# A change to a kernel

A Trainium2 kernel in Tile. Each change is traced through the code before it is run; then its result is given, and at the end why.

## The inputs

From the reference program:

~~~python
D_MODEL = 1024
BATCH = 1
SEQ = 1024
DEPTH = 1
PLE_DIM = 256
D_FF = 2816
EPS = 1e-6
GLA_HEADS = 4
GLA_DK = 128
GLA_DV = 256
GLA_LOWRANK = 16
GLA_TAU = 16.0
GLA_CHUNK = 64
DSA_HEADS = 8
DSA_LATENT = 128
IDX_HEADS = 8
IDX_DIM = 64
TOPK_MAX = 256
Q_BLOCK = 128
REL_BUCKETS = 32
REL_MAX_DIST = 128
IN_SIZES = (
    GLA_HEADS * GLA_DK,
    GLA_HEADS * GLA_DK,
    GLA_HEADS * GLA_DV,
    GLA_HEADS * GLA_DV,
    GLA_LOWRANK,
    DSA_HEADS * DSA_LATENT,
    DSA_LATENT,
    IDX_HEADS * IDX_DIM,
    IDX_DIM,
    IDX_HEADS,
    2 * D_MODEL,
)
D_IN = sum(IN_SIZES)
kernel_name = "gla_dsa_parallel_hybrid_macaron"
_drawn_inputs = setup_inputs
def setup_inputs(seed: int = 0) -> dict:
    key = jax.random.key(seed)
    ks = jax.random.split(key, 24)
    L, D, F = DEPTH, D_MODEL, D_FF
    def dense(k, shape, fan_in):
        return jax.random.normal(k, shape, jnp.float32) * (fan_in ** -0.5)
    def gain(k, shape):
        return 1.0 + 0.05 * jax.random.normal(k, shape, jnp.float32)
    return {
        "x": jax.random.normal(ks[0], (BATCH, SEQ, D), jnp.float32),
        "p": jax.random.normal(ks[1], (DEPTH, BATCH, SEQ, PLE_DIM), jnp.float32),
        "ffn1_norm": gain(ks[2], (L, D)),
        "ffn1_w_in": dense(ks[3], (L, D, 2 * F), D),
        "ffn1_w_out": dense(ks[4], (L, F, D), F),
        "mix_norm": gain(ks[5], (L, D)),
        "mix_w_in": dense(ks[6], (L, D, D_IN), D),
        "gla_alpha_w": dense(ks[7], (L, GLA_LOWRANK, GLA_HEADS * GLA_DK), GLA_LOWRANK),
        "gla_alpha_b": 0.1 * jax.random.normal(ks[8], (L, GLA_HEADS * GLA_DK), jnp.float32),
        "gla_out_norm": gain(ks[9], (L, GLA_HEADS * GLA_DV)),
        "gla_w_out": dense(ks[10], (L, GLA_HEADS * GLA_DV, D), GLA_HEADS * GLA_DV),
        "ckv_norm": gain(ks[11], (L, DSA_LATENT)),
        "dsa_w_out": dense(ks[12], (L, DSA_HEADS * DSA_LATENT, D), DSA_HEADS * DSA_LATENT),
        "rel_bias": 0.5 * jax.random.normal(ks[13], (REL_BUCKETS, DSA_HEADS), jnp.float32),
        "mix_w_out": dense(ks[14], (L, D, D), D),
        "ffn2_norm": gain(ks[15], (L, D)),
        "ffn2_w_in": dense(ks[16], (L, D, 2 * F), D),
        "ffn2_w_out": dense(ks[17], (L, F, D), F),
        "ple_norm": gain(ks[18], (L, D)),
        "ple_w_gate": dense(ks[19], (L, D, D), D),
        "ple_w_proj": dense(ks[20], (L, PLE_DIM, D), PLE_DIM),
        "final_norm": gain(ks[21], (D,)),
    }
def setup_inputs(seed=0):
    import zlib
    import numpy as np
    out = dict(_drawn_inputs(seed))
    spreads = {}
    factors = {'gla_alpha_b': 4.714,
     'gla_out_norm': 11.206,
     'ckv_norm': 8.0,
     'ffn2_norm': 3.299,
     'ple_norm': 55.328}
    for name, (base, spread) in spreads.items():
        noise = np.random.default_rng([zlib.crc32(name.encode()), seed]).standard_normal(out[name].shape)
        drawn = base * np.exp(spread * noise) if base else spread * noise
        out[name] = __import__('jax').numpy.asarray(drawn.astype(out[name].dtype))
    for name, factor in factors.items():
        out[name] = (out[name] * factor).astype(out[name].dtype)
    return out
~~~

## The kernel

This version passes the check below. Parts that the changes do not touch are left out, as marked.

~~~python
import collections
import math
from contextlib import ExitStack
import numpy as np
import concourse.bass as bass
import concourse.tile as tile
from concourse import mybir
F32 = mybir.dt.float32
FR = mybir.dt.float32r
U8 = mybir.dt.uint8
I32 = mybir.dt.int32
AF = mybir.ActivationFunctionType
ALU = mybir.AluOpType
AX = mybir.AxisListType
NOSYNC = mybir.DependencyInfo(mybir.DependencyClass.NoSync, mybir.DependencyReason.DATA)
PSUM = bass.MemoryType.PSUM
DRAM = bass.MemoryType.DRAM
P = 128
T = 1024
KD = 8
NF = 22
KP = KD // 2
FP = NF // 2
WINDOWS = ((0, 4), (4, 8), (8, 11))
ORDER = (0, 1, 2, 3, 4, 5, 6, 7)
AHEAD = 4
EPS = 1e-6
TOPK_PACE = 7.0
LAT_SHARE = 0.99
H = 4
LEVELS = (1, 2, 4, 8, 16, 32, 64)
AH = 8
SCALE = 128.0 ** -0.5
LOW31 = 2 ** 31 - 1
TINY = 2.0 ** -126
SIGNED = 6
TOPK_ROUND = 5.0
FUTURE = -2.0e38
NEG = -1.0e30
SEVEN = (1, 5, 6, 3, 7, 2, 4)
BLOCKS = ((1, 1), (1, 2), (2, 1), (2, 2))
BANK = {1: 0, 6: 0, 7: 0, 4: 0, 5: 1, 3: 1, 2: 2}
G1, GM, G2, GP, GF, GO = (8 * i for i in range(6))
GAB, GCK, NG = 48, 52, 53
MISC, IQ, DKV, GQ, GK, GV, DQ, GR, GT = 0, 1, 5, 6, 10, 14, 22, 30, 38
def F(ap):
    return ap.bitcast(F32)
class Layer:
    def __init__(self, tc, a):
        self.tc, self.nc, self.a = tc, tc.nc, a
        self.pe = None
        self.te, self.ve, self.ac, self.pl = (_InOrder(tc, getattr(tc.nc, e)) for e in ("tensor", "vector", "scalar", "gpsimd"))
    def pool(self, name, bufs=1, side=None, space=None):
        kw = {}
        if space is not None:
            kw["space"] = space
        if space is not DRAM:
            kw["reuse_waits"] = "tile"
        if side is not None:
            kw["side"] = side
        cm = self.tc.tile_pool(name=name, bufs=bufs, **kw)
        return cm
    def unit(self, pool, tag, name, dtype=F32, bufs=None, shape=(P, T)):
        kw = {} if bufs is None else {"bufs": bufs}
        return pool.tile(list(shape), dtype, tag=tag, name=name, **kw)
    def banks(self, **tags):
        if self.pe is not None:
            self.pe.close()
        self.pe = ExitStack()
        self.pp = self.pe.enter_context(self.pool("ps" + "".join(tags), space=PSUM))
        self.tags = tags
        self.turn = {"d": 0, "s": 0}
    def psum(self, shape, dtype, tag=None, name=None):
        if tag in self.tags:
            return self.pp.tile(shape, dtype, tag=tag, name=name, bufs=self.tags[tag])
        more = {"d": "e", "s": "t"}[tag]
        own = {"d": 2, "s": 1}[tag]
        n = own + self.tags.get(more, 0)
        i = self.turn[tag]
        self.turn[tag] = (i + 1) % n
        if i < own:
            return self.pg.tile(shape, dtype, tag=tag, name=name, bufs=own)
        return self.pp.tile(shape, dtype, tag=more, name=name, bufs=self.tags[more])
    def raw(self, src, kt, small=None):
        if small is not None:
            raw = small.tile([P, kt * P], F32, tag="m", name="wr")
        else:
            raw = self.wp.tile([P, kt * P], F32, tag="wr", name="wr", bufs=4)
        self.nc.sync.dma_start(raw, src)
        return raw
    def weight(self, src, kt, small=None, ac=None, eng=None, raw=None):
        nc = self.nc
        if raw is None:
            raw = self.raw(src, kt, small)
        if small is not None:
            wh, wl = (small.tile([P, kt * P], FR, tag="m", name=n) for n in ("wh", "wl"))
        else:
            wh, wl = (self.wp.tile([P, kt * P], FR, tag="w", name=n, bufs=5) for n in ("wh", "wl"))
        (ac or nc.scalar).activation(wh, raw, AF.Copy)
        (eng or self.weng).tensor_tensor(wl, raw, F(wh), op=ALU.subtract)
        return wh, wl
    def dense(self, src, kt, xs, w=None, halves=(0, 1), te=None, mid=None, order=None):
        te = te or self.nc.tensor
        wh, wl = w or self.weight(src, kt)
        ps = {h: self.psum([P, 512], F32, tag="d", name="pd") for h in halves}
        for i, k in enumerate(order or range(kt)):
            self.column(te, ps, (wh, wl), k, xs[k], i == 0, i == kt - 1)
            if mid is not None and i == kt - 3:
                next(mid, None)
        return [(slice(h * 512, h * 512 + 512), ps[h]) for h in halves]
    def column(self, te, ps, w, k, x, first, last):
        (wh, wl), (xh, xl) = w, x
        ks = slice(k * P, (k + 1) * P)
        for ww, moving in ((wh, (xh, xl)), (wl, (xh,))):
            for h in ps:
                for v in moving:
                    te.matmul(ps[h], ww[:, ks], v[:, h * 512:h * 512 + 512],
                              start=first and ww is wh and v is xh, stop=last and ww is wl)
    def split(self, src, pool, tag, gain=None, ac=None, eng=None):
        ac, eng = ac or self.nc.scalar, eng or self.nc.vector
        xh = pool.tile([P, T], FR, tag=tag, name="xh")
        xl = pool.tile([P, T], FR, tag=tag, name="xl")
        if gain is None:
            ac.activation(xh, src, AF.Copy)
            eng.tensor_tensor(xl, src, F(xh), op=ALU.subtract)
        else:
            g = self.gains[:, gain:gain + 1]
            ac.activation(xh, src, AF.Copy, scale=g)
            eng.scalar_tensor_tensor(xl, src, g, F(xh), op0=ALU.mult, op1=ALU.subtract)
        return xh, xl
    def rfactor(self, ss, n, out, direct=True, c0=0, c1=8):
        for _ in self.rsteps(ss, n, out, self.nc.tensor, direct, c0, c1):
            pass
    def rsteps(self, ss, n, out, te, direct=True, c0=0, c1=8):
        nc = self.nc
        nb = c1 - c0
        r = self.rp.tile([P, 8], F32, tag="r8", name="r8", bufs=2)[:, :nb]
# ... lines 138 to 155 left out
        rt = self.rp.tile([P, P], F32, tag="rt", name="rt", bufs=1)
        nc.vector.tensor_copy(rt[:nb, :], pt[:nb, :P])
        row = self.dr.tile([nb, P], F32, name="d_r")
        nc.sync.dma_start(row, rt[:nb, :])
        w = row[:, :]
        nc.sync.dma_start(out[:, c0 * P:c1 * P], bass.AP(w.tensor, w.offset, [[0, P], [1, nb * P]]))
    def products(self, a, w, plain):
        jobs = [_Job(a[w + "i"][f], KP, f < plain) for f in range(NF)]
        for wi, (k0, k1) in enumerate(WINDOWS):
            jobs += [_Job(a[f"{w}o{wi}"][n], k1 - k0) for n in range(KP)]
        return jobs
    def start(self, jobs):
        self.jobs = jobs
        self.loaded, self.ready, self.todo = 0, [], collections.defaultdict(list)
        self.next = (0, 0)
        self.load7()
    def load7(self):
        if self.loaded < len(self.jobs):
            j = self.jobs[self.loaded]
            self.loaded += 1
            for r, row in enumerate(((2, 1), (1, 1))):
                t = self.wp.tile([P, 1024], F32, tag="wr", name="wr", bufs=4)
                self.nc.sync.dma_start(t[:, :2 * j.n], j.src[r])
                for c in range(2):
                    j.blk[row[0], c + 1] = t[:, c * j.n:(c + 1) * j.n]
            j.w = {1: j.blk[1, 1], 2: j.blk[1, 2], 4: j.blk[2, 2], 7: j.blk[2, 1]}
    def sums7(self, job, step, eng=None):
        if job >= len(self.jobs):
            return
        j = self.jobs[job]
        p, x, y, op = (
            (5, (2, 1), (2, 2), ALU.add), (6, 5, (1, 1), ALU.subtract),
            (3, (1, 2), 6, ALU.subtract), (7, (1, 1), (2, 1), ALU.subtract))[step]
        x, y = (j.blk[v] if isinstance(v, tuple) else j.w[v] for v in (x, y))
        if p != 7:
            j.w[p] = self.wsp.tile([P, 512], F32, tag="ws", name="ws")[:, :j.n]
        (eng or self.pl).tensor_tensor(j.w[p], x, y, op=op)
    def headrest(self, src, n):
        w = self.wp.tile([P, 2, 512], FR, tag="w", name="w", bufs=5)
        self.ac.activation(w[:, 0, :n], src, AF.Copy)
        self.ve.tensor_tensor(w[:, 1, :n], src, F(w[:, 0, :n]), op=ALU.subtract)
        return w
    def split7(self):
        job, q = self.next
        if job < len(self.jobs):
            j = self.jobs[job]
            self.ready.append(self.headrest(j.blk[BLOCKS[q]] if j.plain else j.w[SEVEN[q]], j.n))
            self.next = (job, q + 1) if q < (3 if j.plain else 6) else (job + 1, 0)
    def seven(self, job):
        j, ps = self.jobs[job], {}
        for q, p in enumerate(SEVEN):
            at = BANK[p]
            new = at not in ps
            if new:
                ps[at] = self.psum([P, 512], F32, tag="d", name="pd")
            w = self.ready.pop(0)
            for i in range(j.n // P):
                x = j.ops[p][i]
                for ww, half in ((0, 0), (0, 1), (1, 0)):
                    self.te.matmul(ps[at], w[:, ww, i * P:(i + 1) * P], x[:, half * 512:half * 512 + 512],
                                   start=new and i == 0 and ww == 0 and half == 0,
                                   stop=(i + 1) * P == j.n and ww == 1, skip_group_check=True)
            j.done(p, ps[at])
            self.split7()
            if q < 4:
                self.sums7(job + 1, q, self.ve if job in self.crowded else None)
            if q == 3:
                self.load7()
            for f in self.todo.pop((job, q), []):
                f()
            yield q
    def later(self, job, q, f):
        self.todo[job + q // 7, q % 7].append(f)
    def head(self, src, pool, tag, gain=None):
        o = pool.tile([P, T], FR, tag=tag, name="xo")
        if gain is None:
            self.ac.activation(o[:, :512], src, AF.Copy)
        else:
            self.ac.activation(o[:, :512], src, AF.Copy, scale=gain)
        return o
    def rest(self, o, src, gain=None):
        if gain is None:
            self.ve.tensor_tensor(o[:, 512:], src, F(o[:, :512]), op=ALU.subtract)
        else:
            self.ve.scalar_tensor_tensor(o[:, 512:], src, gain, F(o[:, :512]), op0=ALU.mult, op1=ALU.subtract)
    def part(self, src, pool, tag):
        o = self.head(src, pool, tag)
        self.rest(o, src)
        return o
    def ffn(self, x, square, R, rs, gain2, d, keep, pool, hp, xa, follow, beside=None):
        nc = self.nc
        plain = sum(j.plain for j in self.jobs)
        lo, hi = slice(0, 512), slice(512, 1024)
        self.crowded = (NF - 1, NF)
        place = x.place
        def m(name="m"):
            return pool.tile([P, 512], F32, tag="m", name=name)
        if plain:
            for _ in range(4):
                self.split7()
            for j in range(KD):
                x.tile(j)
            for j in range(KD):
                square(j, x.hs[j])
            self.split7()
            self.split7()
            self.load7()
            x.sums(5)
# ... lines 264 to 268 left out
        H = [None] * KD
        hid, ts, sp = d["hid"], d["ts"], d["sp"]
        def source(p, j):
            t, h = {1: (hid[2 * j], lo), 2: (hid[2 * j + 1], lo), 3: (hid[2 * j + 1], hi), 5: (ts[2 * j], lo),
                    4: (ts[2 * j], hi), 6: (ts[2 * j + 1], lo), 7: (ts[2 * j + 1], hi)}[p]
            return t[:, h]
        def feed(wi):
# ... lines 276 to 278 left out
            def ask():
                while todo and len(asked) < 6:
                    p, i = todo.pop(0)
                    t = None
                    if wi or p not in (5, 6):
                        t = m("b")
                        nc.sync.dma_start(t, source(p, k0 + i))
                    asked.append((t, p, i))
            ask()
            yield 0
            for c in range(n):
                ask()
                t, p, i = asked.pop(0)
                if t is None:
                    pl, tag = place(p)
                    ops[wi][p][i] = o = pl.tile([P, T], FR, tag=tag, name="xo")
# ... lines 295 to 298 left out
        def bring(n):
            for j in (2 * n, 2 * n + 1):
                H[j] = hp.tile([P, T], F32, tag="h", name="hr")
                nc.sync.dma_start(H[j], (keep or self.a["xT"])[j])
        us = {}
        def sums(f):
            b1, b2 = us.pop(f - 1), us.pop(f)
            def apart(p, src):
                if f < 2 * WINDOWS[0][1]:
                    xh, xl = (pool.tile([P, 512], FR, tag="m", name="m") for _ in range(2))
                    self.ac.activation(xh, src, AF.Copy)
                    self.ve.tensor_tensor(xl, src, F(xh), op=ALU.subtract)
                    for h, t in ((lo, xh), (hi, xl)):
                        nc.sync.dma_start(sp[f - 1 + p - 5][:, h], F(t))
            ta, tb = (hp.tile([P, T], F32, tag="h", name="ts") for _ in range(2))
            self.later(f + 1, 2, lambda: (
                self.ve.tensor_tensor(ta[:, lo], b1[:, hi], b1[:, lo], op=ALU.subtract),
                self.pl.tensor_tensor(tb[:, hi], b2[:, hi], b1[:, hi], op=ALU.subtract)))
            self.later(f + 1, 4, lambda: self.ve.tensor_tensor(tb[:, lo], b2[:, hi], ta[:, lo], op=ALU.subtract))
            self.later(f + 1, 5, lambda: (
                self.pl.tensor_tensor(ta[:, hi], b2[:, lo], tb[:, lo], op=ALU.subtract),
                nc.sync.dma_start(ts[f - 1], ta), nc.sync.dma_start(ts[f], tb)))
            self.later(f + 1, 3, lambda: apart(5, ta[:, lo]))
            self.later(f + 1, 5, lambda: apart(6, tb[:, lo]))
        def hidden(f):
            g = pool.tile([P, T], F32, tag="t", name="g")
            u = us[f] = hp.tile([P, T], F32, tag="h", name="u")
            tt = self.ve.tensor_tensor
            def times_r(t, h):
                (self.ve if f in self.crowded else self.pl).tensor_tensor(t, t, R[:, h], op=ALU.mult)
            def final(A):
                self.ve.scalar_tensor_tensor(u[:, lo], A, 0.5, g[:, lo], op0=ALU.mult, op1=ALU.mult)
                nc.sync.dma_start(hid[f], u)
                if f % 2:
                    sums(f)
            def done(p, ps):
                if p in (1, 5, 6):
                    t, h = {1: (g, lo), 5: (u, hi), 6: (g, hi)}[p]
                    self.ac.activation(t[:, h], ps, AF.Copy)
                elif p == 7:
                    tt(u[:, hi], u[:, hi], ps, op=ALU.add)
                    self.ac.activation(g[:, hi], g[:, hi], AF.Silu)
                    times_r(g[:, hi], hi)
                elif p == 4:
                    self.ve.scalar_tensor_tensor(u[:, hi], u[:, hi], 0.5, g[:, hi], op0=ALU.mult, op1=ALU.mult)
                    self.ac.activation(g[:, lo], g[:, lo], AF.Silu)
                    times_r(g[:, lo], lo)
                    self.later(f + 1, 1, lambda: final(ps))
                else:
                    h = lo if p == 2 else hi
                    tt(g[:, h], g[:, h], ps, op=ALU.add)
                    tt(g[:, h], g[:, h], R[:, h], op=ALU.mult)
            return done
        def added(n, begin):
            def done(p, ps):
                i, h = {1: (0, lo), 5: (1, hi), 6: (0, hi), 3: (0, hi), 7: (1, hi), 2: (0, lo), 4: (1, lo)}[p]
                if begin and p == 1:
                    for x in (2 * n, 2 * n + 1):
                        H[x] = hp.tile([P, T], F32, tag="h", name="hr")
                t = H[2 * n + i][:, h]
                if begin and p in (1, 5, 6, 4):
                    self.ac.activation(t, ps, AF.Copy)
                else:
                    self.ve.tensor_tensor(t, t, ps, op=ALU.add)
            return done
        def late(x, h):
            t = m()
            nc.sync.dma_start(t, (keep or self.a["xT"])[x][:, h])
            self.later(NF + 2, 2 * x + (h is hi), lambda: self.ve.tensor_tensor(H[x][:, h], H[x][:, h], t, op=ALU.add))
        for f in range(plain, NF):
            self.jobs[f].ops = x.xs
        for wi in range(len(WINDOWS)):
            for n in range(KP):
                j = self.jobs[NF + wi * KP + n]
                j.ops, j.done = ops[wi], added(n, wi == 0 and n == 0)
        pps, ws = [], []
        def matmuls(f, kp, i, a, h, first, last):
            w, o, ps = ws[f][2 * a + i], x.alone[2 * kp + i, h], pps[f][a, h]
            ks = slice(kp * P, (kp + 1) * P)
            for ww, v in ((0, 0), (0, 512), (1, 0)):
                self.te.matmul(ps, w[:, ww, ks], o[:, v:v + 512], start=first and ww == 0 and v == 0,
                               stop=last and ww == 1)
        def evacuate(f):
            g = pool.tile([P, T], F32, tag="t", name="g")
            u = us[f] = (pool.tile([P, T], F32, tag="t", name="u") if f + 1 < plain else
                         hp.tile([P, T], F32, tag="h", name="u"))
            for a, t in enumerate((g, u)):
                for h in (lo, hi):
                    self.ve.tensor_tensor(t[:, h], pps[f][a, h.start], R[:, h], op=ALU.mult)
            self.ac.activation(g, g, AF.Silu)
            self.ve.scalar_tensor_tensor(u, u, 0.5, g, op0=ALU.mult, op1=ALU.mult)
            nc.sync.dma_start(hid[f], u)
            if f % 2:
                sums(f)
        if plain:
            pps.append({(a, h): self.psum([P, 512], F32, tag="d", name="pd") for a in range(2) for h in (0, 512)})
            ws.append([self.ready.pop(0) for _ in BLOCKS])
            for kp in range(KP):
                for a, i in ((a, i) for a in range(2) for i in range(2)) if kp == KP - 1 else \
                        ((a, i) for i in range(2) for a in range(2)):
                    for h in (0, 512):
                        matmuls(0, kp, i, a, h, kp == 0 and i == 0, kp == KP - 1 and i == 1)
            pps.append({})
            ws.append([self.ready.pop(0) for _ in BLOCKS])
            for a, h in ((0, 0), (0, 512), (1, 0), (1, 512)):
                if (a, h) == (1, 0):
                    next(rs, None)
                elif (a, h) == (0, 512):
                    next(rs)
                    x.sums(6)
                elif (a, h) == (1, 512):
                    evacuate(0)
                pps[1][a, h] = self.psum([P, 512], F32, tag="d", name="pd")
                for kp in range(KP):
                    for i in range(2):
                        matmuls(1, kp, i, a, h, kp == 0 and i == 0, kp == KP - 1 and i == 1)
            self.sums7(plain, 0, self.ve)
            self.split7()
            self.sums7(plain, 1, self.ve)
            self.sums7(plain, 2, self.ve)
            self.split7()
            self.split7()
            x.sums(7)
            self.sums7(plain, 3, self.ve)
            self.split7()
            self.later(plain, 1, lambda: evacuate(1))
        else:
            for q in (1, 2):
                self.later(plain, q, lambda: next(rs, None))
        self.later(plain, 0, lambda: x.sums(4))
        for q in (1, 2):
            self.later(plain, q, lambda q=q: x.rests(4, (2 * q - 2, 2 * q - 1)))
        feeds, made, turn = None, 0, 0
        follow, raws, xn = list(follow), [], None
        for job in range(plain, len(self.jobs)):
            if job < NF:
                self.jobs[job].done = hidden(job)
            out = job - NF
            last = job == len(self.jobs) - 1
            if out + 1 in (0, KP, 2 * KP):
                wi = (out + 1) // KP
                made, turn = 0, 0
                total, freed = 7 * (WINDOWS[wi][1] - WINDOWS[wi][0]), self.jobs[job].n // P
            if out == 2 * KP:
                square, Rn, rsn = self.squares(pool)
                xn = [None] * KD
            def take(*js):
                for j in js:
                    xn[j] = self.split(H[j], xa, "x", gain2 + j, self.ac, self.ve)
            for q in self.seven(job):
                if feeds is not None and out + 1 not in (-1, KP - 1, 2 * KP - 1):
                    turn += 1
                    while made < min(total, -(-total * turn // 13), freed * turn):
                        made = next(feeds)
                    if made == total:
                        feeds = None
                if out + 2 in (0, KP, 2 * KP) and q == 5:
                    feeds = feed((out + 2) // KP)
                    next(feeds)
                if 0 <= out < KP - 1 and q == 2:
                    bring(out + 1)
                if out == 1 and q in (3, 5):
                    for h in (lo, hi):
                        late(q // 4, h)
                if out > 2 * KP and q in (2, 4):
                    j = 2 * (out - 2 * KP - 1) + (q == 4)
                    square(j, H[j])
                    if j < 2:
                        take(j)
                if last:
                    if q < len(follow):
                        raws.append(self.raw(follow[q], KD))
# ... lines 471 to 478 left out
    def squares(self, tpool):
        ss = self.unit(self.rp, "ss", "ss", bufs=1)
        R = self.unit(self.rp, "R", "R", bufs=1)
        def square(j, h, tpool=tpool):
            if j == 0:
                self.ac.activation(ss, h, AF.Square)
            else:
                sq = self.unit(tpool, "t", "sq")
                self.ac.activation(sq, h, AF.Square)
                self.ve.tensor_tensor(ss, ss, sq, op=ALU.add)
        return square, R, self.rsteps(ss, T, R, self.te)
    def run(self):
# ... lines 491 to 498 left out
        for nm, n in (("h", 8), ("q", 4), ("k", 4), ("v", 8), ("sgr", 8), ("dq", 8), ("gate", 16),
                      ("og", 16), ("od", 16), ("hid", NF), ("h2", KD)):
            d[nm] = [dr.tile([P, T], F32, name=f"d_{nm}{i}") for i in range(n)]
        d["sp"] = [dr.tile([P, T], F32, name=f"d_sp{i}") for i in range(2 * KP)]
        d["ts"] = [dr.tile([P, T], F32, name=f"d_ts{i}") for i in range(NF)]
        d["dkv"] = dr.tile([P, T], F32, name="d_dkv")
        d["bias"] = dr.tile([P, AH, 256], F32, name="d_bias")
        d["rel"] = dr.tile([AH, 384], F32, name="d_rel")
# ... lines 507 to 510 left out
        xp = ex.enter_context(self.pool("x", bufs=16, side="right"))
        ef = ExitStack()
        hp = _Tagged(ef.enter_context(self.pool("h1")), {"h": 8})
        fp = self.wsp = _Tagged(ef.enter_context(self.pool("f1")), {"xb": 12, "t": 3, "m": 7, "ws": 3})
        self.gains = cp.tile([P, NG], F32, name="gains")
        nc.sync.dma_start(self.gains, a["gains"])
        self.first = []
# ... lines 518 to 524 left out
        self.ident = cp.tile([P, P], F32, name="ident")
        nc.sync.dma_start(self.ident, a["consts"][:, 0:128])
        self.ones = cp.tile([P, P], F32, name="ones")
        nc.vector.memset(self.ones, 1.0)
        self.mhalf = cp.tile([P, 16], F32, name="mhalf")
        nc.vector.memset(self.mhalf, -0.5)
        x = _Operands(self, hs, G1, True, lambda p: (xp, "x") if p < 5 else (fp, "xb"))
        hs, xs, R, rs = self.ffn(x, *self.squares(fp), GM, d, None, fp, hp, xp, (a["wm"][MISC], a["wm"][IQ]))
        for j in range(KD):
            nc.sync.dma_start(d["h"][j], hs[j])
# ... lines 535 to 539 left out
        mv = em.enter_context(self.pool("mv"))
        self.mixer_in(xs, (R, rs), d, mk, mv)
        self.banks(qk=3, pv=1, t=1)
        ea = ExitStack()
        at = ea.enter_context(self.pool("at"))
        gates = self.project([(GT + i, d["gate"][i], AF.Sigmoid) for i in range(16)], xs, R, mv)
        self.weave(self.latent(d, mk, at), gates, LAT_SHARE)
        ea.close()
# ... lines 548 to 552 left out
        ex = ExitStack()
        xp = ex.enter_context(self.pool("x2", bufs=16, side="right"))
        ey = ExitStack()
        yp = ey.enter_context(self.pool("y", bufs=16))
        hp = _Tagged(ey.enter_context(self.pool("h2")), {"h": 8})
        em = ExitStack()
        mg = _Tagged(em.enter_context(self.pool("mg")), {"t": 3})
        hs = [None] * KD
        fp = None
        x = _Operands(self, hs, G2, False, lambda p: (yp, "x") if p in (1, 2, 3, 5) else (fp, "xb"))
        square, R, rs = self.squares(mg)
        last = self.mixer_out(d, mg, xp, yp, hp, x, square)
        em.close()
        ex.close()
        ef = ExitStack()
        fp = self.wsp = _Tagged(ef.enter_context(self.pool("f2")), {"xb": 12, "t": 3, "m": 7, "ws": 3})
        self.start(self.products(a, "w2", 0))
        self.load7()
        self.sums7(0, 0, self.ve)
        self.split7()
        self.sums7(0, 1, self.ve)
        self.split7()
        x.sums(6, range(3))
        self.sums7(0, 2, self.ve)
        self.split7()
        x.sums(7, range(3))
        last()
        square(KD - 1, hs[KD - 1], fp)
        x.sums(6, (3,))
        x.tile(KD - 1)
        self.sums7(0, 3, self.ve)
        self.split7()
        x.sums(7, (3,))
        pxs = []
        def embedding():
            for j in range(2):
                pj = self.unit(fp, "t", "pj")
                nc.sync.dma_start(pj, a["pT"][j])
                pxs.append(self.split(pj, fp, "xb"))
        hs, xs, R, rs = self.ffn(x, square, R, rs, GP, d, d["h2"], fp, hp, yp, (a["wpg"][0], a["wpg"][1]), embedding)
        ss = self.unit(fp, "xb", "ss")
        Rf = self.unit(fp, "xb", "Rf")
        for half in range(2):
            cs = slice(half * 512, half * 512 + 512)
            def gate(n):
                return self.dense(a["wpg"][n], KD, xs, halves=(half,))[0][1]
            def proj(n, te=None):
                return self.dense(None, 2, pxs, w=self.weight(a["wpp"][n], 2, fp), halves=(half,), te=te)[0][1]
            done = []
            if half == 0:
                ws = [self.first.pop(0) for _ in range(2)]
                pgs = [{0: self.psum([P, 512], F32, tag="d", name="pd")} for _ in ws]
                for i, k in enumerate(ORDER[:6]):
                    self.column(self.te, pgs[0], ws[0], k, xs[k], i == 0, False)
                pps = [proj(0, self.te)]
                for i, k in enumerate(ORDER[:6]):
                    self.column(self.te, pgs[1], ws[1], k, xs[k], i == 0, False)
                pps.append(proj(1, self.te))
                for n in range(2):
                    for k in ORDER[6:]:
                        self.column(self.te, pgs[n], ws[n], k, xs[k], False, k == ORDER[-1])
                next(rs)
                pps.append(proj(2, self.te))
                pgs.append({0: self.dense(a["wpg"][2], KD, xs, halves=(0,), te=self.te, mid=rs)[0][1]})
                done = [(pp, pg[0]) for pp, pg in zip(pps, pgs)]
            for n in range(KD):
                pg, pp = done.pop(0)[::-1] if done else (gate(n), proj(n))
                t = self.unit(fp, "t", "t1")
                g, y = t[:, :512], t[:, 512:]
# ... lines 622 to 641 left out
        es.close()
    def weave(self, first, second, share):
        c1 = c2 = 0.0
        while True:
# ... lines 646 to 655 left out
        for _ in second:
            pass
    def mixer_in(self, xs, R, d, mk, mv):
        nc, a = self.nc, self.a
        wm = a["wm"]
        R, rs = R
        cm = mk.tile([P, P], F32, name="cm")
        nc.sync.dma_start(cm, a["consts"][:, 256:384])
        self.m1 = mk.tile([P, 256], F32, name="m1")
# ... lines 665 to 669 left out
        def proj(i, **kw):
            return self.dense(wm[i], KD, xs, **kw)
        first = [proj(MISC, te=self.te, w=self.first.pop(0), order=ORDER)]
        next(rs)
        first.append(proj(IQ, te=self.te, w=self.first.pop(0), mid=rs))
        self.weng = nc.vector
        self.misc = misc = mi.tile([P, T], F32, name="misc")
        for hs, pm in first[0]:
            nc.vector.tensor_tensor(misc[:, hs], pm, R[:, hs], op=ALU.mult)
        zero = mv.tile([P, T], F32, tag="ev", name="zero", bufs=2)
        nc.vector.memset(zero, 0.0)
        kst = mx.tile([P, T], FR, name="kst")
        kz0 = mx.tile([P, T], FR, name="kz0")
        kz1 = mx.tile([P, T], FR, name="kz1")
        klo = mx.tile([P, T], FR, tag="rl", name="klo", bufs=2)
# ... lines 685 to 692 left out
        iw = mx.tile([P, 8, 8], F32, name="iw")
        sc = [None, None] + [mk.tile([P, (b + 1) * P], F32, name=f"sc{b}") for b in range(2, 8)]
        self.sc = sc
        def index_query(n):
            q = mv.tile([P, T], F32, tag="ev", name="iq", bufs=2)
            for hs, pq in proj(IQ + n) if n else first[1]:
                nc.vector.tensor_tensor(q[:, hs], pq, R[:, hs], op=ALU.mult)
            qh = [mx.tile([P, T], FR, tag="qh", name="qh", bufs=4) for _ in range(2)]
            ql = mx.tile([P, T], FR, tag="ql", name="ql", bufs=2)
# ... lines 702 to 708 left out
        def index_score(n, qh, ql):
            for b in range(2, 8):
                nk = (b + 1) * P
                bs = slice(b * P, (b + 1) * P)
                for i in range(2):
# ... lines 714 to 722 left out
                    r = mx.tile([P, T], F32, tag="rl", name="relu", bufs=2)
# ... lines 724 to 741 left out
        dkv = mv.tile([P, T], F32, tag="ev", name="dkv", bufs=2)
# ... lines 743 to 757 left out
        for t, _ in enumerate(self.project(todo, xs, R, mv)):
# ... lines 759 to 766 left out
        for _ in rounds:
            pass
        eg.close()
    def topk(self, sc, cm, mv):
# ... lines 771 to 773 left out
        def small(name, dtype=F32):
            return mv.tile([P, 6], dtype, name=f"k_{name}")
# ... lines 776 to 778 left out
        junk = [mv.tile([P, T], U8, name=f"k_junk{i}") for i in range(2)]
# ... lines 780 to 786 left out
        ve = _InOrder(self.tc, nc.vector)
# ... lines 788 to 800 left out
        def update(bit, signed):
            c = slice(SIGNED - 2, 6) if signed else slice(0, SIGNED - 2)
            ve.tensor_tensor(t[:, c], s[:, c], thr[:, c], op=ALU.is_ge)
            ve.tensor_scalar(inc[:, c], t[:, c], -2.0 ** 31 if bit == 31 else 2.0 ** bit, None, op0=ALU.mult)
            ve.tensor_tensor(key[:, c], key[:, c], inc[:, c], op=ALU.bitwise_or)
            if bit == 31:
                ve.tensor_scalar(flip[:, c], key[:, c], 31, None, op0=ALU.arith_shift_right)
                ve.tensor_scalar(flip[:, c], flip[:, c], LOW31, None, op0=ALU.bitwise_xor)
                ve.tensor_scalar(flip[:, c], flip[:, c], LOW31 if signed else -2 ** 31, None,
                                 op0=ALU.bitwise_and if signed else ALU.bitwise_or)
# ... lines 811 to 846 left out
        for b in bl:
            n, c = (b + 1) * P, slice(b - 2, b - 1)
            le = junk[:, :n]
            eq, cum = (mv.tile([P, T], F32, tag="ev", name=nm, bufs=2)[:, :n] for nm in ("eq", "cum"))
# ... lines 851 to 858 left out
    def project(self, todo, xs, R, mv):
        nc = self.nc
        for w, dst, kind in todo:
            z = mv.tile([P, T], F32, tag="ev", name="z", bufs=2)
# ... lines 863 to 871 left out
    def gla(self, d, gp):
        nc, a = self.nc, self.a
        c8 = "p (c t) -> p c t"
        lm = gp.tile([P, len(LEVELS), 64], U8, name="lm")
        lf = gp.tile([P, len(LEVELS) * 64], F32, tag="A", name="lf", bufs=1)
        nc.sync.dma_start(lf, a["consts"][:, 1024:])
        nc.vector.tensor_copy(lm, lf.rearrange("p (l t) -> p l t", t=64))
        aw = gp.tile([P, H * P], F32, name="aw")
        nc.sync.dma_start(aw, a["alpha_w"])
        BUFS = {"e": 3, "X": 2, "o": 2}
        def u(tag, shape=(P, T), dtype=F32):
            return gp.tile(list(shape), dtype, tag=tag, name=f"g_{tag}", bufs=BUFS.get(tag, 1))
        def quarters(n=P):
            for g in range(2):
                yield slice(g * 4, g * 4 + 4), self.psum([P, 4, n], F32, tag="s", name="pq"), range(4 * g, 4 * g + 4)
        for h in range(H):
# ... lines 888 to 905 left out
            V = u("V", shape=(P, 8, 256))
# ... lines 907 to 914 left out
            A = u("A", shape=(P, 8, P))
# ... lines 916 to 921 left out
            for li, m in enumerate(LEVELS):
                nn = T // (2 * m)
                v3 = lambda t: t.rearrange("p (n j) -> p n j", j=2 * m)
                E, X = u("e"), u("X")
# ... lines 926 to 944 left out
            dec = gp.tile([P, 8], F32, tag="dec", name="dec", bufs=2)
# ... lines 946 to 960 left out
            S = u("S", shape=(P, 8, 256))
# ... lines 962 to 1005 left out
    def latent(self, d, mk, at):
        nc, a = self.nc, self.a
        BUFS = {"l": 5, "pt": 4, "q": 4, "ct": 2}
        def u(tag, shape=(P, T), dtype=F32):
            return at.tile(list(shape), dtype, tag=tag, name=f"a_{tag}", bufs=BUFS.get(tag, 1))
# ... lines 1011 to 1014 left out
        J = u("l")[:, :P]
# ... lines 1016 to 1021 left out
        X = u("pt", shape=(P, 4, 256))
# ... lines 1023 to 1042 left out
        ckh = at.tile([P, 8, P], FR, name="ckh")
        ckl = at.tile([P, 8, P], FR, name="ckl")
# ... lines 1045 to 1053 left out
        for pair in range(AH // 2):
            qs = []
            bias = at.tile([P, 2, 256], F32, tag="bias", name="bias", bufs=2)
# ... lines 1057 to 1061 left out
            for b in range(8):
# ... lines 1063 to 1066 left out
                for i in range(2):
# ... lines 1068 to 1077 left out
                    nm = at.tile([P, 256], F32, tag="nm", name="nm", bufs=4)
# ... lines 1079 to 1082 left out
                    st = at.tile([P, 6], F32, tag="st", name="st", bufs=4)
# ... lines 1084 to 1106 left out
                for s0 in range(0, b + 1, 4):
                    s1 = min(s0 + 4, b + 1)
                    ph = u("pt", shape=(P, 4, 256), dtype=FR)
                    pl = u("pt", shape=(P, 4, 256), dtype=FR)
                    for s in range(s0, s1, 2):
                        e = min(s + 2, s1) - s
# ... lines 1113 to 1116 left out
                        src = pt[:, :e].rearrange("p a b c -> p a (b c)")
                        xs = slice(s - s0, s - s0 + e)
                        nc.scalar.activation(ph[:, xs, :], src, AF.Copy)
                        nc.vector.tensor_tensor(pl[:, xs, :], src, F(ph[:, xs, :]), op=ALU.subtract)
                    for s in range(s0, s1):
                        x = s - s0
# ... lines 1123 to 1125 left out
                oh = at.tile([P, 256], FR, tag="oh", name="oh", bufs=2)
                ol = at.tile([P, 256], FR, tag="ol", name="ol", bufs=2)
# ... lines 1128 to 1134 left out
    def reload(self, src, pool):
        nc = self.nc
        xs = []
        for j in range(KD):
            xh = pool.tile([P, T], FR, tag="x", name="xh")
            xl = pool.tile([P, T], FR, tag="x", name="xl")
            nc.sync.dma_start(F(xh), src[2 * j])
            nc.sync.dma_start(F(xl), src[2 * j + 1])
            xs.append((xh, xl))
        return xs
    def mixer_out(self, d, mg, xp, yp, hp, x, square):
        nc, a = self.nc, self.a
        xs, ys, hs = [], [], x.hs
        ogs = self.reload(d["og"], xp)
        for n in range(KD):
            g = mg.tile([P, T], F32, tag="t", name="g")
            nc.sync.dma_start(g, d["gate"][n])
            y = hp.tile([P, T], F32, tag="h", name=f"y{n}")
            for h_, py in self.dense(a["wgo"][n], KD, ogs):
                nc.vector.tensor_tensor(y[:, h_], py, g[:, h_], op=ALU.mult)
            ys.append(y)
        ods = self.reload(d["od"], yp)
        for n in range(KD):
            g = mg.tile([P, T], F32, tag="t", name="g")
            nc.sync.dma_start(g, d["gate"][8 + n])
            y = ys[n]
            for h_, py in self.dense(a["wdo"][n], KD, ods):
                nc.vector.tensor_tensor(g[:, h_], py, g[:, h_], op=ALU.mult)
            nc.gpsimd.tensor_tensor(y, y, g, op=ALU.add)
            xs.append(self.split(y, xp, "x"))
        for n in range(KD):
            h = hs[n] = hp.tile([P, T], F32, tag="h", name=f"hm{n}")
            nc.sync.dma_start(h, d["h"][n])
            pss = self.dense(a["wmo"][n], KD, xs)
            def add(n=n, h=h, pss=pss):
                for h_, py in pss:
                    self.ve.tensor_tensor(h[:, h_], py, h[:, h_], op=ALU.add)
                nc.sync.dma_start(d["h2"][n], h)
            if n == KD - 1:
                return add
            add()
            square(n, h)
            x.tile(n)
            if n % 2 == 0:
                x.sums(5, (n // 2,))
                x.scaled((n // 2,))
class _InOrder:
    def __init__(self, tc, eng):
        self.tc, self.eng, self.last = tc, eng, None
    def __getattr__(self, name):
        def call(*args, **kw):
            ins = getattr(self.eng, name)(*args, **kw)
            if self.last is not None:
                self.tc.add_manual_dep(ins.ins, self.last, NOSYNC, reason="program order")
            self.last = ins.ins.name
            return ins
        return call
class _Job:
    def __init__(self, src, kps, plain=False):
        self.src, self.n, self.blk, self.plain = src, kps * P, {}, plain
class _Operands:
    def __init__(self, layer, hs, gain, plain, place):
        self.k, self.hs, self.plain, self.place = layer, hs, plain, place
        self.xs = {p: [None] * KP for p in SEVEN}
        self.alone, self.at = {}, {}
        self.gains = [layer.gains[:, gain + j:gain + j + 1] for j in range(KD)]
    def tile(self, j):
        lo, hi = slice(0, 512), slice(512, 1024)
        k, h, g = self.k, self.hs[j], self.gains[j]
        two = ([(1, lo)] + [(0, hi)] * self.plain) if j % 2 == 0 else [(3, hi), (2, lo)]
        os = [k.head(h[:, c], *self.place(p), g) for p, c in two]
        for (p, c), o in zip(two, os):
            k.rest(o, h[:, c], g)
            self.alone[j, c.start] = o
            if p:
                self.xs[p][j // 2] = o
    def scaled(self, kps=range(KP)):
        for c in (slice(0, 512), slice(512, 1024)):
            for kp in kps:
                t = self.hs[2 * kp][:, c]
                self.k.ac.activation(t, t, AF.Copy, scale=self.gains[2 * kp])
    def sums(self, p, kps=range(KP)):
        lo, hi = slice(0, 512), slice(512, 1024)
        for kp in kps:
            y1, y2 = self.hs[2 * kp], self.hs[2 * kp + 1]
            if p == 5:
                self.at[p, kp] = o = y1[:, lo]
                self.k.ve.tensor_tensor(o, y1[:, hi], o, op=ALU.subtract)
            else:
                self.at[p, kp] = o = {6: y1[:, lo], 7: y1[:, hi], 4: y2[:, lo]}[p]
                self.k.ve.scalar_tensor_tensor(o, y2[:, lo] if p == 4 else y2[:, hi], self.gains[2 * kp + 1],
                                               y1[:, hi] if p == 7 else y1[:, lo], op0=ALU.mult, op1=ALU.subtract)
        for kp in kps:
            self.xs[p][kp] = self.k.head(self.at[p, kp], *self.place(p), self.gains[2 * kp] if p == 5 else None)
        if p != 4:
            self.rests(p, kps)
    def rests(self, p, kps=range(KP)):
        for kp in kps:
            self.k.rest(self.xs[p][kp], self.at[p, kp], self.gains[2 * kp] if p == 5 else None)
class _Tagged:
    def __init__(self, pool, bufs):
        self.p, self.b = pool, bufs
    def tile(self, shape, dtype, tag=None, name=None, bufs=None):
        return self.p.tile(shape, dtype, tag=tag, name=name, bufs=bufs or self.b.get(tag, 1))
def _bucket(dist):
    d = np.maximum(dist, 0)
    ratio = np.maximum(d, 1).astype(np.float32) / np.float32(16)
    large = 16 + (np.log(ratio) / np.float32(math.log(8.0)) * np.float32(16)).astype(np.int32)
    return np.where(d < 16, d, np.minimum(large, 31))
def _consts():
# ... lines 1245 to 1251 left out
    for j in range(256):
        b = int(_bucket(np.array(255 - j)))
        c[b, 640 + j] += r
        c[31, 640 + j] -= r
    for l, m in enumerate(LEVELS):
        node, up = i // (2 * m), (i % (2 * m)) >= m
        c[:, 1024 + l * 64:1024 + (l + 1) * 64] = ((node[:, None] == node[None, :]) & (~up[:, None]))[:, up]
    return c
def _tiles(w, n):
    kt = w.shape[0] // P
    return np.ascontiguousarray(w.reshape(kt, P, n, P).transpose(2, 1, 0, 3).reshape(n, P, kt * P))
def _blocks(w, kp, n, pairs):
    w = w.reshape(kp, 2, P, 2, n, P) if pairs == "far" else w.reshape(kp, 2, P, n, 2, P).transpose(0, 1, 2, 4, 3, 5)
    w = w.transpose(4, 3, 2, 1, 0, 5)[:, ::-1]
    return np.ascontiguousarray(w).reshape(n, 2, P, 2 * kp * P)
def _cols(v):
    return v.reshape(-1, P).T
# ... lines 1269 to 1297 left out
def kernel(**inputs):
# ... lines 1299 to 1302 left out
    aps = {n: nc.dram_tensor(n, v.shape, mybir.dt.from_np(v.dtype), kind="ExternalInput").ap()
           for n, v in arrays.items()}
    aps["out"] = nc.dram_tensor("out", (KD, P, T), F32, kind="ExternalOutput").ap()
# ... lines 1306 to 1311 left out
~~~

## The check

Each version is built for the chip and then run in the instruction-level simulator with its race detector on. The run must end, and the outputs must be finite and agree with the reference within bounds. A version can fail by a data race, a semaphore race, a deadlock, NaN or inf, wrong values, a read of memory that it has not written, or a refusal by the build. The simulator fills memory that was never written with NaN and refuses most reads of bytes that still belong to an earlier tile. Tile gives a tile its slot at its first write; tiles of one tag take their slots in the order in which the code first writes them, while other ready work may be reordered; a deadlock over slots is found when the kernel is built. The race detector takes semaphore waits and drains, with what follows from them, as order. Queue order serves between TensorE's matmuls and transposes, except in the row-tile case below; on another engine it does not order a compute instruction's write after an earlier compute instruction's read, whatever the distance. It also counts as data races, when nothing orders them, two engines on one PSUM bank and 32-partition quadrant, reads included; two matmuls from different row tiles of one tiling mode into one bank and quadrant; and two Pool instructions in which different Q7 cores both read or both write the same 16 partitions, the cores being counted from each operand's start partition. A wait on an engine's compute instruction covers its earlier compute instructions. Most reads of SBUF or PSUM bytes last written under another tensor's name are refused, padding included.

## Change 1, to the kernel above

~~~diff
--- before.py
+++ after.py
@@ -217,9 +217,10 @@
                                    stop=(i + 1) * P == j.n and ww == 1, skip_group_check=True)
             j.done(p, ps[at])
             self.split7()
-            if q < 4:
-                self.sums7(job + 1, q, self.ve if job in self.crowded else None)
-            if q == 3:
+            step = q - 3 if job == 0 else q
+            if 0 <= step < 4:
+                self.sums7(job + 1, step, self.ve if job in self.crowded else None)
+            if step == 3:
                 self.load7()
             for f in self.todo.pop((job, q), []):
                 f()
@@ -322,7 +323,7 @@
             self.later(f + 1, 5, lambda: apart(6, tb[:, lo]))
         def hidden(f):
             g = pool.tile([P, T], F32, tag="t", name="g")
-            u = us[f] = hp.tile([P, T], F32, tag="h", name="u")
+            u = us[f] = (hp if f or plain else pool).tile([P, T], F32, tag="h" if f or plain else "t", name="u")
             tt = self.ve.tensor_tensor
             def times_r(t, h):
                 (self.ve if f in self.crowded else self.pl).tensor_tensor(t, t, R[:, h], op=ALU.mult)
@@ -348,7 +349,16 @@
                     h = lo if p == 2 else hi
                     tt(g[:, h], g[:, h], ps, op=ALU.add)
                     tt(g[:, h], g[:, h], R[:, h], op=ALU.mult)
-            return done
+            def first(p, ps):
+                if p == 3:
+                    held.append(ps)
+                    return
+                if p == 7:
+                    next(rs, None)
+                    done(3, held.pop())
+                done(p, ps)
+            held = []
+            return done if f or plain else first
         def added(n, begin):
             def done(p, ps):
                 i, h = {1: (0, lo), 5: (1, hi), 6: (0, hi), 3: (0, hi), 7: (1, hi), 2: (0, lo), 4: (1, lo)}[p]
@@ -422,12 +432,15 @@
             self.sums7(plain, 3, self.ve)
             self.split7()
             self.later(plain, 1, lambda: evacuate(1))
+            self.later(plain, 0, lambda: x.sums(4))
+            for q in (1, 2):
+                self.later(plain, q, lambda q=q: x.rests(4, (2 * q - 2, 2 * q - 1)))
         else:
-            for q in (1, 2):
-                self.later(plain, q, lambda: next(rs, None))
-        self.later(plain, 0, lambda: x.sums(4))
-        for q in (1, 2):
-            self.later(plain, q, lambda q=q: x.rests(4, (2 * q - 2, 2 * q - 1)))
+            end = KD - 1
+            self.later(0, 0, lambda: (x.tile(end, (0,)), x.bare(7, (KP - 1,))))
+            self.later(0, 1, lambda: (x.heads(7), x.rests(7), x.tile(end, (1,))))
+            self.later(0, 2, lambda: (next(rs), x.bare(4, (KP - 1,)), x.heads(4)))
+            self.later(0, 3, lambda: x.rests(4))
         feeds, made, turn = None, 0, 0
         follow, raws, xn = list(follow), [], None
         for job in range(plain, len(self.jobs)):
@@ -561,28 +574,25 @@
         fp = None
         x = _Operands(self, hs, G2, False, lambda p: (yp, "x") if p in (1, 2, 3, 5) else (fp, "xb"))
         square, R, rs = self.squares(mg)
-        last = self.mixer_out(d, mg, xp, yp, hp, x, square)
+        self.wsp = _Halves(mg)
+        def begin():
+            self.start(self.products(a, "w2", 0))
+            for i in (0, 1, 3, 2):
+                self.sums7(0, i, self.ve)
+        last = self.mixer_out(d, mg, xp, yp, hp, x, square, begin)
+        for _ in range(3):
+            self.split7()
         em.close()
         ex.close()
         ef = ExitStack()
         fp = self.wsp = _Tagged(ef.enter_context(self.pool("f2")), {"xb": 12, "t": 3, "m": 7, "ws": 3})
-        self.start(self.products(a, "w2", 0))
         self.load7()
-        self.sums7(0, 0, self.ve)
-        self.split7()
-        self.sums7(0, 1, self.ve)
-        self.split7()
-        x.sums(6, range(3))
-        self.sums7(0, 2, self.ve)
-        self.split7()
-        x.sums(7, range(3))
+        x.heads(6, range(KP - 1))
         last()
+        x.bare(6, (KP - 1,))
+        x.heads(6, (KP - 1,))
+        x.rests(6)
         square(KD - 1, hs[KD - 1], fp)
-        x.sums(6, (3,))
-        x.tile(KD - 1)
-        self.sums7(0, 3, self.ve)
-        self.split7()
-        x.sums(7, (3,))
         pxs = []
         def embedding():
             for j in range(2):
@@ -1142,7 +1152,7 @@
             nc.sync.dma_start(F(xl), src[2 * j + 1])
             xs.append((xh, xl))
         return xs
-    def mixer_out(self, d, mg, xp, yp, hp, x, square):
+    def mixer_out(self, d, mg, xp, yp, hp, x, square, begin):
         nc, a = self.nc, self.a
         xs, ys, hs = [], [], x.hs
         ogs = self.reload(d["og"], xp)
@@ -1162,10 +1172,18 @@
                 nc.vector.tensor_tensor(g[:, h_], py, g[:, h_], op=ALU.mult)
             nc.gpsimd.tensor_tensor(y, y, g, op=ALU.add)
             xs.append(self.split(y, xp, "x"))
+        w = raws = None
         for n in range(KD):
+            if n == KD - 2:
+                raws = [self.raw(a["wmo"][i], KD) for i in (n, n + 1)]
+                begin()
+                w = self.weight(None, KD, raw=raws[0])
             h = hs[n] = hp.tile([P, T], F32, tag="h", name=f"hm{n}")
             nc.sync.dma_start(h, d["h"][n])
-            pss = self.dense(a["wmo"][n], KD, xs)
+            pss = self.dense(a["wmo"][n], KD, xs, w=w)
+            if n == KD - 2:
+                w = self.weight(None, KD, raw=raws[1])
+                self.split7()
             def add(n=n, h=h, pss=pss):
                 for h_, py in pss:
                     self.ve.tensor_tensor(h[:, h_], py, h[:, h_], op=ALU.add)
@@ -1173,11 +1191,14 @@
             if n == KD - 1:
                 return add
             add()
+            x.tile(n)
             square(n, h)
-            x.tile(n)
             if n % 2 == 0:
                 x.sums(5, (n // 2,))
                 x.scaled((n // 2,))
+            else:
+                for p in (6, 7, 4):
+                    x.bare(p, (n // 2,))
 class _InOrder:
     def __init__(self, tc, eng):
         self.tc, self.eng, self.last = tc, eng, None
@@ -1192,16 +1213,27 @@
 class _Job:
     def __init__(self, src, kps, plain=False):
         self.src, self.n, self.blk, self.plain = src, kps * P, {}, plain
+class _Halves:
+    def __init__(self, pool):
+        self.pool, self.half = pool, None
+    def tile(self, shape, dtype, tag, name):
+        if self.half is None:
+            t = self.pool.tile([P, T], dtype, tag="t", name=name)
+            t, self.half = t[:, :512], t[:, 512:]
+        else:
+            t, self.half = self.half, None
+        return t
 class _Operands:
     def __init__(self, layer, hs, gain, plain, place):
         self.k, self.hs, self.plain, self.place = layer, hs, plain, place
         self.xs = {p: [None] * KP for p in SEVEN}
         self.alone, self.at = {}, {}
         self.gains = [layer.gains[:, gain + j:gain + j + 1] for j in range(KD)]
-    def tile(self, j):
+    def tile(self, j, which=(0, 1, 2)):
         lo, hi = slice(0, 512), slice(512, 1024)
         k, h, g = self.k, self.hs[j], self.gains[j]
         two = ([(1, lo)] + [(0, hi)] * self.plain) if j % 2 == 0 else [(3, hi), (2, lo)]
+        two = [t for i, t in enumerate(two) if i in which]
         os = [k.head(h[:, c], *self.place(p), g) for p, c in two]
         for (p, c), o in zip(two, os):
             k.rest(o, h[:, c], g)
@@ -1214,6 +1246,11 @@
                 t = self.hs[2 * kp][:, c]
                 self.k.ac.activation(t, t, AF.Copy, scale=self.gains[2 * kp])
     def sums(self, p, kps=range(KP)):
+        self.bare(p, kps)
+        self.heads(p, kps)
+        if p != 4:
+            self.rests(p, kps)
+    def bare(self, p, kps=range(KP)):
         lo, hi = slice(0, 512), slice(512, 1024)
         for kp in kps:
             y1, y2 = self.hs[2 * kp], self.hs[2 * kp + 1]
@@ -1224,10 +1261,9 @@
                 self.at[p, kp] = o = {6: y1[:, lo], 7: y1[:, hi], 4: y2[:, lo]}[p]
                 self.k.ve.scalar_tensor_tensor(o, y2[:, lo] if p == 4 else y2[:, hi], self.gains[2 * kp + 1],
                                                y1[:, hi] if p == 7 else y1[:, lo], op0=ALU.mult, op1=ALU.subtract)
+    def heads(self, p, kps=range(KP)):
         for kp in kps:
             self.xs[p][kp] = self.k.head(self.at[p, kp], *self.place(p), self.gains[2 * kp] if p == 5 else None)
-        if p != 4:
-            self.rests(p, kps)
     def rests(self, p, kps=range(KP)):
         for kp in kps:
             self.k.rest(self.xs[p][kp], self.at[p, kp], self.gains[2 * kp] if p == 5 else None)
~~~

### Trace

1. The diff, in order:
   - `seven`: in job 0 the sums7 steps move to q=3..6, with `load7` at q=6 (tags ws, wr).
   - `hidden`: with f=0 and plain=0, `u` moves from tag h to tag t, and p=3 is held until p=7, where `next(rs, None)` runs.
   - Hooks at the start of the jobs: the plain branch keeps its own; the other branch gets four new hooks on job 0.
   - `run`: `_Halves(mg)` serves ws, and `begin` runs inside `mixer_out`; three `split7` calls follow before `em.close()`.
   - `mixer_out`: prefetched raws for n=6 and n=7 (wr, w), `tile` before `square`, `bare` of 6, 7, 4 at odd n.
   - `_Halves` is new; `tile(j, which)`; `sums` is cut into `bare`, `heads`, `rests`.

2. `step = q - 3 if job == 0 else q`. Does this touch the first ffn? The loop there is `range(plain, len(self.jobs))`, and its plain branch builds `pps[1]` for job 1, so it presumes two plain jobs and job 0 never enters `seven`. In the second ffn, `products(a, "w2", 0)` makes plain 0. Before job 0 `ready` holds p=1,5,6,3 and `next` is (0,4). The split7 calls at q=0,1,2 take p=7,2,4 of job 0. q=3 takes p=1 of job 1, straight from `blk`, loaded by the `load7` in `run`. Then step 0 makes w[5]; q=4 splits p=5; step 1 makes w[6]; q=5 splits p=6; step 2 makes w[3]; q=6 splits p=3; step 3 makes 7 in place and job 2 is loaded. Job 1, q=0 splits p=7. Every value exists one step before its split.

3. Slots of wr (4). Job 2's two tiles need job 0's two; the last reader is the split of p=4 at q=2, ahead of q=6. Slots of ws in f2 (3): job 1 makes 5,6,3; job 2's w[5] at job 1 q=0 needs job 1's w[5], whose readers are step 1 and the split, both at job 0 q=4. No cycle.

4. `begin` runs steps 0,1,3,2. Is step 3 before step 2 safe? Step 3 writes 7 over blk (2,1); step 2 reads blk (1,2) and w[6]; step 0, the reader of (2,1), is already emitted. Values are the same. `_Halves.tile` takes the keywords `tag` and `name` exactly as `sums7` passes them. First call: tile A low half (5); second: A high half (6); third: tile B low half (3). `j.n` is 4*128 = 512, so the slice fits. B's high half is never written or read.

5. Does mg's tag t (3) hold? First writes run sq4, sq5, A, B, sq6. B takes a slot that sq4 or an earlier square left; sq6 needs sq5, freed by its add into `ss`. The last readers of A and B are the splits of p=5,6,3, all issued before `em.close()`. `square(7)` gets `fp` explicitly, so mg is not used afterwards.

6. Slots of wr and w in `mixer_out`. wr: raw6, raw7, then two for job 0; the latter need raw4 and raw5, freed by the weight splits for 4 and 5. w (5): 5h,5l,6h,6l,7h, then 7l and the first split need 5h and 5l, freed by dense 5. Dense 5 needs PSUM freed by earlier `add` calls, which precede in `self.ve`'s chain. After the loop, splits two and three need 6h and 6l (dense 6), and split four needs 7h (dense 7). Dense 7's PSUM comes from `add(6)` or earlier; does it wait on `last()`, which comes later? No: `last()` only reads dense 7's own result. No cycle. Which w does dense take? For n<6 `w=None`, so it loads its own; n=6 takes raws[0]'s and n=7 raws[1]'s. Correct rows, since `(n, n + 1)` is (6, 7).

7. Early in-place sums. Even n: `tile`, `square`, `sums(5)` overwrites y1 low with hi-lo, then `scaled`. Odd n: `tile(n)` reads both halves of y2, `square` reads all of y2, and only then does `bare(4)` overwrite y2 low. The h2 store is issued in `add`, before. `bare(6)` writes y1 low, `bare(7)` writes y1 high, and `bare(4)` reads y1 low after 6 changed it, as the old order 6,7,4 did. Later `heads(6)` reads `at[6, kp]`, which nothing has altered since. These writes cross from ACT reads to Vector writes; they are tracked tile accesses.

8. The last pair. `last()` completes hs[7]; `bare(6,(3,))` changes hs[6] low; all heads and rests of 6 follow; `square(7)` reads hs[7], untouched so far. Hook q=0: `tile(7,(0,))` selects (3, hi), then `bare(7)` changes hs[6] high, reading hs[7] high. Hook q=1: heads and rests of 7, then (2, lo). Hook q=2: `bare(4)` overwrites hs[7] low, after (2, lo) was read. Hook q=3: rests of 4. Uses: p=3 at q=3, p=7 at q=4, p=2 at q=5, p=4 at q=6, each after its producer. Operands 1 and 5 for kp=3 come from n=6. `j.ops = x.xs` holds the lists, so later entries are seen.

9. Operand slots. yp takes 1,2,3,5 for four kp: 16 of 16. f2's xb takes 6,7,4 for four kp: 12 of 12, first written in that order, and `fp` is bound before the first `heads(6)`. The lambda looks `fp` up late, and `bare` never calls `place`, so the early None does no harm.

10. Is R complete before its first use? `next(rs)` runs at q=2; at q=4 `first` calls `next(rs, None)`, then `done(3, ...)`. Two advances, as before; rsteps' body is partly left out, and the count matches the removed hooks. The held bank: BANK[3] is 1, shared with p=5 only, and p=2 opens bank index 2, so no matmul writes the held one between. g high receives `+ps` and `*R` before p=7's Silu. `held` is bound before `first` is called.

11. `u` of f=0 in tag t (3). First writes: sq7, g0, u0, g1 (needs sq7, freed by its add), g2 (needs g0, last used in `final(0)` at hook (1,1)), g3 (needs u0 or g1). u0's last reads are at hook (2,2), before job 3. Would u0 have fitted tag h? All eight are the hs tiles, still read by q=1; hence the move. u1 at job 1 q=1 takes hs[0]'s slot, whose last readers are rests 6 and 7 and `bare(4)`, all earlier.

12. Plain branch: `sums(4)` is still bare plus heads, with the rests hooks at q=1,2 after `evacuate(1)` as before; `sums` for 5, 6, 7 keeps its order. Unchanged.

13. Weighing: no fault was met. The riskiest new access is `bare(4)` overwriting y2 low early, closed by `x.tile(n)` and `square(n, h)` standing before it; next is the held p=3 bank, closed by BANK. What remains is the unseen part of rsteps and slot timing. The forecast is that the version passes.

Verdict before the run: it passes the check (chance of passing: 86 in 100).

### Result

The version passed the check. It also gave the right result on a Trainium2 chip.

## Why change 1 passed

A near version deadlocked:

~~~text
DeadlockException: Deadlock detected!
Tile wr_15550 (needed by I-15551, InstDMACopy from kernel.py::178) is waiting for a slot of tag 'wr' (without tag= or offset=, a tile's tag is its name) of pool 'w1' (bufs=4); all of that tag's slots are held by wr_15192, wr_15194, wr_15346, wr_15348.
Tile u_15370 (needed by I-15405, InstActivation from kernel.py::1207) is waiting for a slot of tag 'h' of pool 'h2' (bufs=8); all of that tag's slots are held by hm0_14752, hm1_14823, hm2_14896, hm3_14969, hm4_15042, hm5_15115, hm6_15206, hm7_15280.
If the tiles on a line above must be live at the same time, raise bufs= for their tag or give some of them another tag.
[cut]
~~~

From that version to this one:

~~~diff
--- before.py
+++ after.py
@@ -324,5 +324,5 @@
         def hidden(f):
             g = pool.tile([P, T], F32, tag="t", name="g")
-            u = us[f] = hp.tile([P, T], F32, tag="h", name="u")
+            u = us[f] = (hp if f or plain else pool).tile([P, T], F32, tag="h" if f or plain else "t", name="u")
             tt = self.ve.tensor_tensor
             def times_r(t, h):
~~~

The closest place is `u` of f=0. Its first write is `self.ac.activation(t[:, h], ps, AF.Copy)` for p=5 at q=1, on the ordered ScalarE chain. Tag `h` of pool `h2` has 8 slots, and all hold `hm0` to `hm7`. `j.done(p, ps[at])` precedes the hooks of the same q. The change moves `x.heads(7)` and `x.rests(7)` into hook (0, 1), and they read the high halves of the even tiles. The heads and rests of 4, at q=2 and q=3, read the low halves of the odd ones. So every `hm` tile still has a reader behind that activation, and no slot can come free.

The near version differs only in the `u` line. Its message names `u_15370`, needed by an InstActivation, against all eight `hm` tiles. The `wr_15550` line is likely a consequence: the splits that would free `wr` queue on ScalarE behind the same activation.

`(hp if f or plain else pool)` moves u0 to tag `t` (3 slots), where sq7, g0 and u0 fit. In the old kernel `sums(7)` ran before job 0 and `sums(4)` at hook (0, 0), so `hm0` had no reader left when `u` was first written. The deciding rule, slots given at first write plus in-order chaining, comes from the code and the stated Tile behaviour.

The trace in hindsight. The forecast was right. Step 11 decided it: "All eight are the hs tiles, still read by q=1; hence the move", and its count of tag `t` recounts correctly. It did not spell out that the readers sit behind `u`'s activation on one engine.

Step 8 is false in one detail, "all heads and rests of 6 follow": `x.heads(6, range(KP - 1))` stands before `last()`, so only the kp=3 head and all four rests follow. The result does not depend on it.

Step 10 partly rested on rsteps, whose body is partly left out. The pass settles, for the simulator, that two advances suffice and the slot timing builds; the chip run gave the right result separately.

To carry over. When reads of old tiles are moved into hooks that run after a new tile of the same tag is first written on an in-order engine chain, check that some old tile has its last reader before that write.
